# A change to a kernel

A Trainium2 kernel in Tile for eight cores. Each change is traced through the code before it is run; then its result is given, and at the end why.

## The inputs

From the reference program:

~~~python
D_MODEL = 1024
BATCH = 1
SEQ = 2048
DEPTH = 1
N_MEM = 256
RMS_EPS = 1e-6
RG_HEADS = 8
RG_HEAD_DIM = 64
RG_W = RG_HEADS * RG_HEAD_DIM
CONV_WIDTH = 4
LRU_C = 8.0
DA_HEADS = 4
DA_HEAD_DIM = 64
DA_V_DIM = 2 * DA_HEAD_DIM
DA_W = DA_HEADS * DA_V_DIM
LAYER_INDEX = 1
LAMBDA_INIT = 0.8 - 0.6 * math.exp(-0.3 * (LAYER_INDEX - 1))
Q_BLOCK = 128
XA_HEADS = 4
XA_HEAD_DIM = 128
XA_W = XA_HEADS * XA_HEAD_DIM
D_MIX = RG_W + DA_W + XA_W
IN_SPLITS = [RG_W, RG_W,
             DA_HEADS * 2 * DA_HEAD_DIM, DA_HEADS * 2 * DA_HEAD_DIM,
             DA_W, DA_W,
             XA_W, XA_W]
D_IN = sum(IN_SPLITS)
kernel_name = "hymba_style_rglru_diffattn_memxattn_layer"
_first_inputs = setup_float32
_narrow_inputs = setup_float32
~~~

The reference program's inputs, by name, type and shape, before any split over the cores:

~~~text
x: bfloat16 [1, 2048, 1024]
mem: bfloat16 [1, 256, 1024]
g_pre: bfloat16 [1024]
g_mem: bfloat16 [1024]
w_in: bfloat16 [1024, 4096]
w_mem_kv: bfloat16 [1024, 1024]
conv_w: bfloat16 [4, 512]
conv_b: bfloat16 [512]
w_rg_a: bfloat16 [8, 64, 64]
b_rg_a: bfloat16 [512]
w_rg_x: bfloat16 [8, 64, 64]
b_rg_x: bfloat16 [512]
lru_lambda: bfloat16 [512]
lambda_q1: bfloat16 [64]
lambda_k1: bfloat16 [64]
lambda_q2: bfloat16 [64]
lambda_k2: bfloat16 [64]
g_subln: bfloat16 [128]
w_out: bfloat16 [1536, 1024]
g_post: bfloat16 [1024]
~~~

## The kernel

This version passes the check below.

~~~python
import math
import ml_dtypes
import numpy as np
from concourse import bass, mybir
from concourse.replica_groups import get_cc_xor_peer_info
F32 = mybir.dt.float32
BF = mybir.dt.bfloat16
I32 = mybir.dt.int32
AF = mybir.ActivationFunctionType
OP = mybir.AluOpType
AX = mybir.AxisListType
ET = mybir.EngineType
POOL = ET.Pool
LAMBDA_INIT = 0.8 - 0.6 * math.exp(-0.3 * 0)
EPS = 1e-6
RGX, RGG, DQ, DK, DV, DG, XQ, XG = range(8)
SAFE_PROD = (8.0 * 60.0) ** 2
NEG = -1e30
def input_shard_spec():
    return {}
def kernel(tc, ins, outs):
    from contextlib import ExitStack
    nc = tc.nc
    out = outs[0]
    x, mem = ins["x"], ins["mem"]
    sp, act, dve, pe, pool = nc.sync, nc.scalar, nc.vector, nc.tensor, nc.gpsimd
    pid = nc.partition_id()
    h = pid // 2
    j = pid % 2
    ident_np = np.eye(128, dtype=np.float32)
    tri_np = np.triu(np.ones((128, 128), dtype=np.float32))
    neg_np = (1.0 - np.tril(np.ones((128, 128), dtype=np.float32))) * NEG
    cbf = nc.inline_tensor(np.concatenate([ident_np, tri_np, neg_np], axis=1).astype(ml_dtypes.bfloat16), name="cbf_tab")
    jt = np.zeros((8, 128, 4), dtype=np.float32)
    for r in range(8):
        jt[r, :, 0] = r % 2
        jt[r, :, 1] = 1 - r % 2
        jt[r, :, 2] = (1 - r % 2) * NEG
    jtab = nc.inline_tensor(jt, name="j_tab")
    with ExitStack() as es:
        big = es.enter_context(tc.sbuf_pool(name="big", bufs=1))
        wk = es.enter_context(tc.sbuf_pool(name="wk", bufs=2))
        def T(shape, dt, name):
            return big.tile(shape, dt, name=name)
        k_par = [T([128, 1024], BF, f"k_par{m}") for m in range(2)]
        v_par = T([128, 8, 130], BF, "v_par")
        tail_par = T([128, 8, 4], BF, "tail_par")
        carr = T([128, 2, 16], F32, "carr")
        kmax = T([128, 2, 2], F32, "kmax")
        yRA = T([128, 2, 4, 2, 128], BF, "yRA")
        yRD = [T([128, 4, 128], BF, f"yRD{c}") for c in range(2)]
        G = [T([128, 8, 1024], BF, f"G{c}") for c in range(2)]
        consts = T([128, 384], BF, "consts")
        ident, tri, negm = consts[:, 0:128], consts[:, 128:256], consts[:, 256:384]
        jv = T([128, 4], F32, "jv")
        w = T([128, 8, 8, 128], BF, "w")
        wkv = T([128, 8, 2, 128], BF, "wkv")
        wo = T([128, 12, 1024], BF, "wo")
        prow_g = T([16, 128], BF, "prow_g")
        prow = T([16, 128], BF, "prow")
        lamr = T([128, 4, 64], BF, "lamr")
        wga = T([128, 128], BF, "wga")
        wgx = T([128, 128], BF, "wgx")
        gpost = T([128, 1024], BF, "gpost")
        xres = T([128, 2, 1024], BF, "xres")
        early_cm = tc.sbuf_pool(name="early", bufs=1)
        early = early_cm.__enter__()
        xn = early.tile([128, 8, 1024], BF, name="xn")
        memn = T([128, 2, 1024], BF, "memn")
        xv = x[0].rearrange("(i j p) d -> p j i d", j=2, p=128)
        wv = ins["w_in"].rearrange("(k p) (g h f) -> p k h g f", p=128, g=8, h=4)
        def load_x(q):
            sp.dma_start(out=xn[:, 2 * q : 2 * q + 2, :], in_=xv[:, bass.ds(j, 1), 2 * q : 2 * q + 2, :].rearrange("p a i d -> p (a i) d"))
        def load_w(g):
            sp.dma_start(out=w[:, :, g, :], in_=wv[:, :, bass.ds(h, 1), g, :].rearrange("p k a f -> p k (a f)"))
        act.dma_start(out=consts[:], in_=cbf[:, :])
        act.dma_start(out=prow_g[0:8, :], in_=ins["g_pre"].rearrange("(k p) -> k p", p=128))
        act.dma_start(out=prow_g[8:16, :], in_=ins["g_mem"].rearrange("(k p) -> k p", p=128))
        wkvv = ins["w_mem_kv"].rearrange("(k p) (g h f) -> p k h g f", p=128, g=2, h=4)
        load_x(0)
        load_x(1)
        load_x(2)
        load_w(RGX)
        load_x(3)
        for g in (DK, DV, DQ):
            load_w(g)
        sp.dma_start(out=memn[:], in_=mem[0].rearrange("(b p) d -> p b d", p=128))
        for g in range(2):
            sp.dma_start(out=wkv[:, :, g, :], in_=wkvv[:, :, bass.ds(h, 1), g, :].rearrange("p k a f -> p k (a f)"))
        for g in (XQ, RGG, DG, XG):
            load_w(g)
        wov = ins["w_out"].rearrange("(k p) d -> p k d", p=128)
        xr = x[0].rearrange("(c h j p) d -> p c h j d", c=2, h=4, j=2)
        xr4 = x[0].rearrange("(t a j b p) d -> t p a j b d", t=4, a=2, j=2, b=2)
        def load_wo(k):
            pool.memset(wo[0:1, k, 0:1], 0.0)
            sp.dma_start(out=wo[:, k : k + 2, :], in_=wov[:, k : k + 2, :])
        def load_post():
            pool.memset(gpost[0:1, 0:1], 0.0)
            sp.dma_start(out=gpost[:], in_=ins["g_post"].rearrange("(a f) -> a f", a=1).broadcast_to([128, 1024]))
            sp.dma_start(out=xres[:, 0, :], in_=xr[:, 0, bass.ds(h, 1), bass.ds(j, 1), :].rearrange("p a b d -> p (a b d)"))
            for t in (2, 3):
                src = xr4[t, :, bass.ds(pid // 4, 1), bass.ds(j, 1), bass.ds(h % 2, 1), :].rearrange("p a j b d -> p (a j b d)")
                sp.dma_start(out=xres[64 * t - 128 : 64 * t - 64, 1, :], in_=src)
        pool.dma_start(out=jv[:], in_=jtab[bass.ds(pid, 1), :, :].rearrange("a p f -> (a p) f"))
        dve.memset(prow[:], 0.0)
        pool.dma_start(out=prow[0:4, :], in_=ins["conv_w"][:, bass.ds(h * 128, 128)])
        for n, nm in enumerate(["conv_b", "b_rg_a", "b_rg_x", "lru_lambda"]):
            pool.dma_start(out=prow[4 + n : 5 + n, :], in_=ins[nm].rearrange("(a f) -> a f", a=1)[:, bass.ds(h * 128, 128)])
        pool.dma_start(out=prow[8:9, :], in_=ins["g_subln"].rearrange("(a f) -> a f", a=1))
        dve.memset(wga[:], 0.0)
        dve.memset(wgx[:], 0.0)
        for t, nm in ((wga, "w_rg_a"), (wgx, "w_rg_x")):
            for e in range(2):
                pool.dma_start(out=t[64 * e : 64 * e + 64, 64 * e : 64 * e + 64], in_=ins[nm][bass.ds(h * 2 + e, 1), :, :].rearrange("a p f -> (a p) f"))
        for n, nm in enumerate(["lambda_q1", "lambda_k1", "lambda_q2", "lambda_k2"]):
            act.dma_start(out=lamr[:, n, :], in_=ins[nm].rearrange("(a f) -> a f", a=1).broadcast_to([128, 64]))
        eps_c = T([128, 1], F32, "eps_c")
        dve.memset(eps_c[:], EPS)
        c16 = T([128, 1], F32, "c16")
        dve.memset(c16[:], 0.0625)
        ind = T([128, 4], BF, "ind")
        dve.memset(ind[:], 0.0)
        dve.memset(ind[0:64, 0:1], 1.0)
        dve.memset(ind[64:128, 1:2], 1.0)
        dve.memset(ind[:, 2:3], 0.5 ** 0.5)
        ones3 = T([3, 1], BF, "ones3")
        dve.memset(ones3[:], 1.0)
        psS = es.enter_context(tc.psum_pool(name="psS", bufs=4))
        psO = es.enter_context(tc.psum_pool(name="psO", bufs=1))
        slots = {"n": 0, "all": True}
        def stile(dt=F32, n=512):
            slots["n"] += 1
            if slots["all"] and slots["n"] % 2:
                return psO.tile([128, n], dt, name="s_ps", tag=f"o{slots['n'] // 2 % 4}")
            return psS.tile([128, n], dt, name="s_ps", tag="s")
        hnT = T([128, 8, 1024], BF, "hnT")
        memT = T([128, 8, 256], BF, "memT")
        k_own = [T([128, 1024], BF, f"k_own{m}") for m in range(2)]
        v_own = T([128, 8, 130], BF, "v_own")
        tail_own = T([128, 8, 4], BF, "tail_own")
        qz = [T([128, 1024], BF, f"qz{m}") for m in range(2)]
        xqT = T([128, 1024], BF, "xqT")
        kmT = T([128, 256], BF, "kmT")
        vm = T([128, 2, 130], BF, "vm")
        sg = {g: T([128, 1024], BF, f"sg{g}") for g in (RGG, DG, XG)}
        rgx = T([128, 8, 132], BF, "rgx")
        yA = T([128, 2, 4, 2, 128], BF, "yA")
        yD = [T([128, 4, 128], BF, f"yD{c}") for c in range(2)]
        pool.memset(v_own[:, :, 128:130], 1.0)
        pool.memset(vm[:, :, 128:130], 1.0)
        for m in range(2):
            oh = slice(64 - 64 * m, 128 - 64 * m)
            for t in (k_own[m], k_par[m]):
                pool.memset(t[oh, :], 0.0)
                pool.memset(t[64 - 64 * m : 65 - 64 * m, :], 1.0)
            pool.memset(qz[m][oh, :], 0.0)
        ss = T([128, 16], F32, "ss")
        rst = T([128, 16], F32, "rst")
        pG = T([128, 16], F32, "pG")
        gpre, gmem = pG[:, 0:8], pG[:, 8:16]
        def blk(t, b0, n, f=128):
            return t.rearrange("p (b f) -> p b f", f=f)[:, b0 : b0 + n, :]
        def rsqrt_mean(o, s, n):
            act.activation(o, s, AF.Ln, scale=1.0 / n, bias=eps_c[:])
            act.activation(o, o, AF.Exp, scale=-0.5)
        def norm_stats(src, blks, base, late=False):
            hb = []
            for n, b in enumerate(blks):
                sq = wk.tile([128, 1024], BF, name="sqk", tag="sqk")
                col = ss[:, base + b : base + b + 1]
                if n % 2 and not late:
                    dve.scalar_tensor_tensor(sq[:], src[:, b, :], 1.0, src[:, b, :], OP.mult, OP.mult, accum_out=col)
                else:
                    act.activation(sq[:], src[:, b, :], AF.Square, accum_out=col)
                if n % 2:
                    rsqrt_mean(rst[:, base + b - 1 : base + b + 1], ss[:, base + b - 1 : base + b + 1], 1024)
                    for bb in (b - 1, b):
                        t = src[:, bb, :] if late else early.tile([128, 1024], BF, name="hn", tag="hn", bufs=4)
                        dve.tensor_scalar(t if late else t[:], src[:, bb, :], rst[:, base + bb : base + bb + 1], None, OP.mult)
                        hb.append(t)
            return hb
        def norm_tr(hb, dstT, g, col0, late=False):
            W = len(hb) * 128
            for dk in range(8):
                ps = stile(BF, 1024)
                for b, t in enumerate(hb):
                    pe.transpose(ps[:, b * 128 : b * 128 + 128], t[:, dk * 128 : dk * 128 + 128], ident)
                o = dstT[:, dk, col0 : col0 + W]
                if dk % 2 and not late:
                    act.activation(o, ps[:, 0:W], AF.Copy, scale=g[:, dk : dk + 1])
                else:
                    dve.tensor_scalar(o, ps[:, 0:W], g[:, dk : dk + 1], None, OP.mult)
        def projT(g, hf, tag=None):
            ps = psO.tile([128, 512], F32, name="g_ps", tag=tag) if tag else stile()
            for dk in range(8):
                pe.matmul(ps[:], w[:, dk, g, :], hnT[:, dk, hf * 512 : hf * 512 + 512], start=dk == 0, stop=dk == 7)
            return ps
        def gate_half(g, hf, ps=None):
            if ps is None or isinstance(ps, str):
                ps = projT(g, hf, ps)
            th = wk.tile([128, 512], BF, name="th", tag="th")
            act.activation(th[:], ps[:], AF.Tanh, scale=0.5)
            dve.scalar_tensor_tensor(sg[g][:, hf * 512 : hf * 512 + 512], th[:], 1.0, ps[:], OP.add, OP.mult)
        def gate(g):
            for hf in range(2):
                gate_half(g, hf)
        def proj_k(hf):
            cs = slice(hf * 512, hf * 512 + 512)
            ps = projT(DK, hf)
            act.copy(k_own[0][0:64, cs], ps[0:64, :])
            dve.tensor_copy(k_own[1][64:128, cs], ps[64:128, :])
        def proj_v(hf):
            ps = stile()
            for b in range(4):
                for dk in range(8):
                    pe.matmul(ps[:, b * 128 : b * 128 + 128], hnT[:, dk, (4 * hf + b) * 128 : (4 * hf + b) * 128 + 128], w[:, dk, DV, :], start=dk == 0, stop=dk == 7)
            dve.tensor_copy(v_own[:, 4 * hf : 4 * hf + 4, 0:128], blk(ps[:], 0, 4))
        def proj_x(hf):
            ps = projT(RGX, hf)
            act.copy(rgx[:, 4 * hf : 4 * hf + 4, 4:132], blk(ps[:], 0, 4))
            act.copy(tail_own[:, 4 * hf : 4 * hf + 4, :], blk(ps[:], 0, 4)[:, :, 124:128])
        es.enter_context(tc.manual_schedule())
        act.preload_act_table_set("natural_log_exp_and_others")
        pps = stile(BF, 1024)
        pe.transpose(pps[:, 0:16], prow_g[:], ident[0:16, 0:16])
        dve.tensor_copy(pG[:], pps[:, 0:16])
        hb = norm_stats(xn, (0, 1, 2, 3), 0)
        norm_tr(hb[0:2], hnT, gpre, 0)
        norm_tr(hb[2:4], hnT, gpre, 256)
        hb = norm_stats(xn, (4, 5, 6, 7), 0)
        proj_x(0)
        proj_k(0)
        norm_tr(hb[0:2], hnT, gpre, 512)
        norm_tr(hb[2:4], hnT, gpre, 768)
        early_cm.__exit__(None, None, None)
        rgp = es.enter_context(tc.sbuf_pool(name="rgp", bufs=1, reuse_waits="tile"))
        def R(shape, dt, name):
            return rgp.tile(shape, dt, name=name)
        proj_x(1)
        with tc.collective(
            replica_groups=[list(range(8))],
            shared_outs=[k_par[0][:], k_par[1][:], v_par[:], tail_par[:], carr[:], kmax[:], yRA[:], yRD[0][:], yRD[1][:], G[0][:], G[1][:]],
            sems=11,
        ) as cc:
            s_t, s_kv, s_c, s_a, s_y0, s_y1, s_y2, s_g0, s_g1, s_g2, s_g3 = cc.sems
            s_y = (s_y0, s_y1, s_y2)
            def arms():
                for arm in tc.SwitchCoreId([POOL], n=256):
                    def peer(x, arm=arm):
                        p = get_cc_xor_peer_info(arm.logical, x, node_id_4=arm.node_id_4)
                        return p, bin(p.peer_dma_mask).count("1")
                    yield arm, arm.logical % 8, peer
            def send(p, dst, src, sem):
                cc.remote_dma(dst, src, remote_sem=sem, pid=p.peer_pid, routing_id=p.peer_routing_id, dma_engine_mask=p.peer_dma_mask)
            for arm, me, peer in arms():
                p, n = peer(1)
                send(p, tail_par[:], tail_own[:], s_t)
                cc.wait_inc(s_t, n, acquire=[tail_par[:]])
            pT = T([128, 16], F32, "pT")
            pps = stile(BF, 1024)
            pe.transpose(pps[:, 0:16], prow[:], ident[0:16, 0:16])
            dve.tensor_copy(pT[:], pps[:, 0:16])
            cw = pT[:, 0:4]
            cb, ba, bx, lrl, gsub = (pT[:, 4 + n : 5 + n] for n in range(5))
            drv = T([128, 8], F32, "drv")
            ba2, bx2, m4sp, m512sp, gs4, lamn, m8sp = (drv[:, n : n + 1] for n in range(7))
            dve.tensor_scalar(ba2, ba, 0.5, None, OP.mult)
            dve.tensor_scalar(bx2, bx, 0.5, None, OP.mult)
            sp1 = T([128, 4], F32, "sp1")
            dve.tensor_scalar(sp1[:, 2:3], lrl, -1.0, 0.0, OP.mult, OP.max)
            dve.scalar_tensor_tensor(sp1[:, 0:1], sp1[:, 2:3], 2.0, lrl, OP.mult, OP.add)
            act.activation(sp1[:, 1:2], sp1[:, 0:1], AF.Exp, scale=-1.0)
            act.activation(sp1[:, 1:2], sp1[:, 1:2], AF.Ln, bias=1.0)
            dve.tensor_add(sp1[:, 3:4], sp1[:, 1:2], sp1[:, 2:3])
            dve.tensor_scalar(m4sp, sp1[:, 3:4], -4.0, None, OP.mult)
            dve.tensor_scalar(m8sp, sp1[:, 3:4], -8.0, None, OP.mult)
            dve.tensor_scalar(m512sp, sp1[:, 3:4], -512.0, None, OP.mult)
            dve.tensor_scalar(gs4, gsub, 0.5 * (1.0 - LAMBDA_INIT), None, OP.mult)
            lp = T([128, 2, 64], F32, "lp")
            ls = T([128, 2], F32, "ls")
            for n in range(2):
                dve.tensor_mul(lp[:, n, :], lamr[:, 2 * n, :], lamr[:, 2 * n + 1, :])
            dve.tensor_reduce(ls[:], lp[:], AX.X, OP.add)
            act.activation(ls[:], ls[:], AF.Exp)
            dve.tensor_sub(lamn, ls[:, 1:2], ls[:, 0:1])
            dve.tensor_scalar(lamn, lamn, -LAMBDA_INIT, None, OP.add)
            proj_k(1)
            tps = T([128, 9, 4], BF, "tps")
            dve.memset(tps[:, 0, :], 0.0)
            dve.tensor_copy(tps[:, 1:9, :], tail_par[:])
            hal = T([128, 8, 4], F32, "hal")
            dve.tensor_scalar(hal[:], tps[:, 0:8, :], jv[:, 1:2], None, OP.mult)
            dve.scalar_tensor_tensor(rgx[:, :, 0:4], tps[:, 1:9, :], jv[:, 0:1], hal[:], OP.mult, OP.add)
            xc = R([128, 8, 128], F32, "xc")
            xcb = R([128, 1024], BF, "xcb")
            dve.tensor_scalar(xc[:], rgx[:, :, 4:132], cw[:, 3:4], cb, OP.mult, OP.add)
            for k in (2, 1, 0):
                o = xc[:] if k else blk(xcb[:], 0, 8)
                dve.scalar_tensor_tensor(o, rgx[:, :, 1 + k : 129 + k], cw[:, k : k + 1], xc[:], OP.mult, OP.add)
            bq = T([128, 8], F32, "bq")
            nk = T([128, 8], F32, "nk")
            def norms2(pair, col):
                sk = wk.tile([128, 1024], BF, name="sqk", tag="sqk")
                for m in range(2):
                    hr = slice(64 * m, 64 * m + 64)
                    pool.tensor_mul(sk[hr, :], pair[m][hr, :], pair[m][hr, :])
                def mm():
                    ps = stile()
                    for b in range(8):
                        pe.matmul(ps[:, 2 * b : 2 * b + 2], sk[:, b * 128 : b * 128 + 128], ind[:, 0:2], start=True, stop=True)
                    dve.tensor_reduce(col, ps[:, 0:16].rearrange("p (b m) -> p m b", m=2), AX.X, OP.max)
                return mm
            def norms1(src, n, col):
                sk = wk.tile([128, 1024], BF, name="sqk", tag="sqk")
                pool.tensor_mul(sk[:, 0 : 128 * n], src, src)
                def mm():
                    ps = stile()
                    for b in range(n):
                        pe.matmul(ps[:, b : b + 1], sk[:, b * 128 : b * 128 + 128], ind[:, 2:3], start=True, stop=True)
                    dve.tensor_reduce(col, ps[:, 0:n], AX.X, OP.max)
                return mm
            mm_k = norms2(k_own, kmax[:, 0, :])
            hb = norm_stats(memn, (0, 1), 8, True)
            proj_v(0)
            proj_v(1)
            def proj_q(hf):
                ps = projT(DQ, hf)
                act.copy(qz[0][0:64, hf * 512 : hf * 512 + 512], ps[0:64, :])
                dve.tensor_copy(qz[1][64:128, hf * 512 : hf * 512 + 512], ps[64:128, :])
            proj_q(0)
            proj_q(1)
            norm_tr(hb, memT, gmem, 0, True)
            mm_k()
            load_wo(0)
            for arm, me, peer in arms():
                p, n = peer(1)
                for m in range(2):
                    hr = slice(64 * m, 64 * m + 64)
                    send(p, k_par[m][hr, :], k_own[m][hr, :], s_kv)
                send(p, v_par[:], v_own[:], s_kv)
                send(p, kmax[:, 1, :], kmax[:, 0, :], s_kv)
            mm_q = norms2(qz, bq[:, 0:2])
            load_wo(2)
            cown = T([128, 16], F32, "cown")
            def rg_gate(wg, b2, th):
                for hf in range(2):
                    ps = stile()
                    pe.matmul(ps[:], wg[:], xcb[:, hf * 512 : hf * 512 + 512], start=True, stop=True)
                    act.activation(th[:, hf * 512 : hf * 512 + 512], ps[:], AF.Tanh, scale=0.5, bias=b2)
            thr = R([128, 1024], F32, "thr")
            thi = R([128, 1024], BF, "thi")
            a = R([128, 8, 128], F32, "a")
            a2 = R([128, 1024], F32, "a2")
            u = R([128, 8, 128], F32, "u")
            hs = xc[:].rearrange("p b f -> p (b f)")
            af, uf = a[:].rearrange("p b f -> p (b f)"), u[:].rearrange("p b f -> p (b f)")
            rg_gate(wga, ba2, thr)
            rg_gate(wgx, bx2, thi)
            act.activation(a2[:], thr[:], AF.Exp, scale=m8sp, bias=m8sp)
            dve.scalar_tensor_tensor(uf, thi[:], 1.0, xcb[:], OP.add, OP.mult)
            dve.tensor_reduce(cown[:, 0:8], blk(thr[:], 0, 8), AX.X, OP.add)
            dve.tensor_scalar(a2[:], a2[:], 1.0 - 2.0 ** -24, None, OP.min)
            act.preload_act_table_set("natural_log_exp_and_others")
            ps = stile()
            for dk in range(8):
                pe.matmul(ps[:, 0:256], wkv[:, dk, 0, :], memT[:, dk, :], start=dk == 0, stop=dk == 7)
            act.copy(kmT[:], ps[:, 0:256])
            ps = stile()
            for b in range(2):
                for dk in range(8):
                    pe.matmul(ps[:, b * 128 : b * 128 + 128], memT[:, dk, b * 128 : b * 128 + 128], wkv[:, dk, 1, :], start=dk == 0, stop=dk == 7)
            act.copy(vm[:, :, 0:128], blk(ps[:], 0, 2))
            mm_m = norms1(kmT[:], 2, nk[:, 2:3])
            act.activation(a2[:], a2[:], AF.Ln, scale=-0.0625, bias=c16[:])
            act.activation(a2[:], a2[:], AF.Exp, scale=0.5)
            act.activation(af, thr[:], AF.Exp, scale=m4sp, bias=m4sp)
            act.activation(cown[:, 0:8], cown[:, 0:8], AF.Exp, scale=m4sp, bias=m512sp)
            act.preload_act_table_set("exp_and_others")
            for hf in range(2):
                ps = projT(XQ, hf)
                dve.tensor_copy(xqT[:, hf * 512 : hf * 512 + 512], ps[:])
                if not hf:
                    mm_q()
            mm_x = norms1(xqT[:], 8, bq[:, 2:3])
            a0 = T([128, 8, 1], F32, "a0")
            dve.tensor_mul(uf, uf, a2[:])
            dve.tensor_copy(a0[:], a[:, :, 0:1])
            dve.memset(a[:, :, 0:1], 0.0)
            dve.tensor_tensor_scan(hs, af, uf, 0.0, OP.mult, OP.add)
            dve.tensor_copy(cown[:, 8:16], blk(hs, 0, 8)[:, :, 127])
            for arm, me, peer in arms():
                cc.wait_inc(s_kv, 4 * peer(1)[1], acquire=[k_par[0][:], k_par[1][:], v_par[:], kmax[:, 1, :]])
            kx = T([3, 4], F32, "kx")
            kok = T([3, 1], BF, "kok")
            flag = T([1, 1], I32, "flag")
            def flag_maxima():
                dve.tensor_max(nk[:, 0:2], kmax[:, 0, :], kmax[:, 1, :])
                kqb = T([128, 2, 32], BF, "kqb")
                dve.memset(kqb[:], 0.0)
                dve.tensor_copy(kqb[:, 0, 0:3], nk[:, 0:3])
                dve.tensor_copy(kqb[:, 1, 0:3], bq[:, 0:3])
                tp = stile(BF, 1024)
                for n in range(2):
                    pe.transpose(tp[0:32, n * 128 : n * 128 + 128], kqb[:, n, :], ident)
                return tp
            def flag_check(tp):
                dve.tensor_reduce(kx[:, 0:2], tp[0:3, 0:256].rearrange("p (n f) -> p n f", f=128), AX.X, OP.max)
                dve.tensor_mul(kx[:, 2:3], kx[:, 0:1], kx[:, 1:2])
                dve.tensor_scalar(kok[:], kx[:, 2:3], SAFE_PROD, None, OP.is_lt)
                ps = stile()
                pe.matmul(ps[0:1, 0:1], ones3[:], kok[:], start=True, stop=True)
                act.copy(flag[:], ps[0:1, 0:1])
            def yA_parts(c, t):
                if c == 0:
                    return [(yA[:, 0, :, t, :], 0, 4, 128)]
                return [(yA[:, 1, :, t, 64 * e : 64 * e + 64], 8 + 4 * e, 4, 64) for e in range(2)]
            def rg_carry():
                cseq = T([128, 2, 8, 2], F32, "cseq")
                for k in range(2):
                    dve.tensor_copy(cseq[:, k, :, :], carr[:, :, 8 * k : 8 * k + 8].rearrange("p j b -> p b j"))
                cst = T([128, 18], F32, "cst")
                dve.memset(cst[:, 0:1], 0.0)
                dve.tensor_tensor_scan(cst[:, 1:17], cseq[:, 0, :, :].rearrange("p b j -> p (b j)"), cseq[:, 1, :, :].rearrange("p b j -> p (b j)"), 0.0, OP.mult, OP.add)
                cin = T([128, 8, 1], F32, "cin")
                cs2 = cst[:].rearrange("p (b j) -> p b j", j=2)
                dve.tensor_scalar(cin[:], cs2[:, 0:8, 0:1], jv[:, 1:2], None, OP.mult)
                dve.scalar_tensor_tensor(cin[:], cs2[:, 0:8, 1:2], jv[:, 0:1], cin[:], OP.mult, OP.add)
                dve.tensor_mul(cin[:], cin[:], a0[:])
                dve.tensor_add(u[:, :, 0:1], u[:, :, 0:1], cin[:])
            def rg_finish():
                dve.tensor_tensor_scan(hs, af, uf, 0.0, OP.mult, OP.add)
            def rg_gated():
                for o, lo, n, f in yA_parts(0, 0) + yA_parts(1, 0):
                    pool.tensor_mul(o, blk(hs, lo, n, f), blk(sg[RGG][:], lo, n, f))
            XS = 128.0 ** -0.5
            PX = [[T([128, 512], BF, f"PX{c}{m}") for m in range(2)] for c in range(2)]
            def xattn_parts(c):
                P = PX[c]
                ox = wk.tile([128, 4, 128], BF, name="ox", tag="ox")
                def probs():
                    for m in range(2):
                        ps = stile()
                        pe.matmul(ps[:], kmT[:, m * 128 : m * 128 + 128], xqT[:, c * 512 : c * 512 + 512], start=True, stop=True)
                        act.activation(P[m][:], ps[:], AF.Exp, scale=XS)
                def probs_safe():
                    for q in range(4):
                        ps = stile()
                        pe.matmul(ps[:, 0:256], xqT[:, c * 512 + q * 128 : c * 512 + q * 128 + 128], kmT[:], start=True, stop=True)
                        mx = wk.tile([128, 1], F32, name="mx", tag="mx")
                        dve.tensor_reduce(mx[:], ps[:, 0:256], AX.X, OP.max)
                        dve.tensor_scalar(mx[:], mx[:], -XS, None, OP.mult)
                        pq = wk.tile([128, 256], BF, name="pq", tag="pq")
                        act.activation(pq[:], ps[:, 0:256], AF.Exp, scale=XS, bias=mx[:])
                        pt = stile(BF, 1024)
                        for m in range(2):
                            pe.transpose(pt[:, m * 128 : m * 128 + 128], pq[:, m * 128 : m * 128 + 128], ident)
                        for m in range(2):
                            dve.tensor_copy(P[m][:, q * 128 : q * 128 + 128], pt[:, m * 128 : m * 128 + 128])
                def weighted():
                    for qq in range(2):
                        o = stile()
                        for q in range(2):
                            for m in range(2):
                                pe.matmul(o[:, q * 129 : q * 129 + 129], P[m][:, (2 * qq + q) * 128 : (2 * qq + q) * 128 + 128], vm[:, m, 0:129], start=m == 0, stop=m == 1)
                        rx = wk.tile([128, 2], F32, name="rx", tag="rx")
                        dve.reciprocal(rx[:], o[:, 0:258].rearrange("p (q f) -> p q f", f=129)[:, :, 128])
                        o3 = o[:, 0:258].rearrange("p (q f) -> p q f", f=129)[:, :, 0:128]
                        dve.tensor_mul(ox[:, 2 * qq : 2 * qq + 2, :], o3, rx[:].unsqueeze(2).broadcast_to([128, 2, 128]))
                def gated():
                    tp = stile(BF, 1024)
                    for q in range(4):
                        pe.transpose(tp[:, q * 128 : q * 128 + 128], ox[:, q, :], ident)
                    for o, lo, n, f in yA_parts(c, 1):
                        dve.scalar_tensor_tensor(o, blk(tp[:], lo - c * (512 // f), n, f), 0.5, blk(sg[XG][:], lo, n, f), OP.mult, OP.mult)
                return probs, probs_safe, weighted, gated
            xa = [xattn_parts(c) for c in range(2)]
            gate(RGG)
            mm_x()
            mm_m()
            tp = flag_maxima()
            xa[0][0]()
            xa[1][0]()
            flag_check(tp)
            xg0 = projT(XG, 0, "o3")
            slots["all"] = False
            for arm, me, peer in arms():
                tot = 0
                for xx in (0, 1):
                    p, n = peer(xx)
                    send(p, carr[:, me % 2, :], cown[:], s_c)
                    tot += n
                cc.wait_inc(s_c, tot, acquire=[carr[:]])
            for k in (8, 10, 4, 6):
                load_wo(k)
            load_post()
            fv = nc.values_load(flag[:], engines=[ET.PE, ET.Activation, ET.DVE], min_val=0, max_val=3)
            with tc.If(fv < 3):
                for c in range(2):
                    xa[c][1]()
                for m in range(2):
                    row = 64 - 64 * m
                    zt = wk.tile([128, 1024], BF, name="zt", tag="sqk")
                    dve.memset(zt[:], 0.0)
                    for b in range(8):
                        mx4 = wk.tile([128, 8], F32, name="mx4", tag="mx4")
                        dve.memset(mx4[:], NEG)
                        for s, kk in ((0, k_own[m]), (1, k_par[m])):
                            for g0 in range(0, b + 1, 4):
                                nb = min(4, b + 1 - g0)
                                ps = stile()
                                pe.matmul(ps[:, 0 : nb * 128], qz[m][:, b * 128 : b * 128 + 128], kk[:, g0 * 128 : (g0 + nb) * 128], start=True, stop=True)
                                full = nb if g0 + nb <= b else nb - 1
                                slot = 4 * s + 2 * (g0 // 4)
                                if full:
                                    dve.tensor_reduce(mx4[:, slot : slot + 1], ps[:, 0 : full * 128], AX.X, OP.max)
                                if full < nb:
                                    dg = wk.tile([128, 128], F32, name="dg", tag="dg")
                                    pd = ps[:, full * 128 : full * 128 + 128]
                                    if s == 0:
                                        dve.tensor_add(dg[:], pd, negm)
                                    else:
                                        dve.tensor_scalar(dg[:], pd, jv[:, 2:3], None, OP.add)
                                    dve.tensor_reduce(mx4[:, slot + 1 : slot + 2], dg[:], AX.X, OP.max)
                        mm = wk.tile([128, 1], F32, name="mm", tag="mm")
                        dve.tensor_reduce(mm[:], mx4[:], AX.X, OP.max)
                        dve.tensor_scalar(zt[:, b * 128 + row : b * 128 + row + 1], mm[:], -1.0, None, OP.mult)
                    tp = stile(BF, 1024)
                    for b in range(8):
                        pe.transpose(tp[:, b * 128 : b * 128 + 128], zt[:, b * 128 : b * 128 + 128], ident)
                    dve.tensor_copy(qz[m][row : row + 1, :], tp[row : row + 1, :])
            oT = blk(thr[:], 0, 8)
            ob = blk(xcb[:], 0, 8)
            s1 = T([128, 16], F32, "s1")
            def combine(q, O):
                last = q >= 6
                r = wk.tile([128, 2], F32, name="r", tag="r")
                t = wk.tile([128, 128], F32, name="t", tag="t")
                osq = wk.tile([128, 128], F32, name="osq", tag="osq")
                o = oT[:, q, :]
                dve.reciprocal(r[:], O[:, 0:258].rearrange("p (q f) -> p q f", f=129)[:, :, 128])
                if last:
                    act.activation(t[:], O[:, 0:128], AF.Copy, scale=r[:, 0:1])
                else:
                    dve.tensor_scalar(t[:], O[:, 0:128], r[:, 0:1], None, OP.mult)
                dve.tensor_scalar(r[:, 1:2], r[:, 1:2], lamn, None, OP.mult)
                dve.scalar_tensor_tensor(o, O[:, 129:257], r[:, 1:2], t[:], OP.mult, OP.add)
                if last:
                    act.activation(osq[:], o, AF.Square, accum_out=s1[:, q : q + 1])
                else:
                    dve.scalar_tensor_tensor(osq[:], o, 1.0, o, OP.mult, OP.mult, accum_out=s1[:, q : q + 1])
            def norm(q0, n):
                rsqrt_mean(s1[:, 8 + q0 : 8 + q0 + n], s1[:, q0 : q0 + n], 128)
                for q in range(q0, q0 + n):
                    dve.tensor_scalar(ob[:, q, :], oT[:, q, :], s1[:, 8 + q : 9 + q], None, OP.mult)
            def gated(q0, n):
                tp = stile(BF, 1024)
                for q in range(n):
                    pe.transpose(tp[:, q * 128 : q * 128 + 128], ob[:, q0 + q, :], ident)
                dve.scalar_tensor_tensor(yD[q0 // 4][:, q0 % 4 : q0 % 4 + n, :], blk(tp[:], 0, n), gs4, blk(sg[DG][:], q0, n), OP.mult, OP.mult)
            def scores(t, i, s):
                off = max(i - 2 * t, 0) * 128
                W = 256 - off
                kk = k_own if s == 0 else k_par
                P = wk.tile([128, 512], BF, name="P1", tag="P1", bufs=8)
                S = stile()
                for m in range(2):
                    pe.matmul(S[:, m * W : m * W + W], kk[m][:, i * 128 : i * 128 + 128], qz[m][:, t * 256 + off : t * 256 + 256], start=True, stop=True)
                act.activation(P[:, 0 : 2 * W], S[:, 0 : 2 * W], AF.Exp, scale=0.125)
                if i >= 2 * t:
                    d = P[:, 0 : 2 * W].rearrange("p (m w) -> p m w", m=2)[:, :, 0:128]
                    if s == 0:
                        (pool if t == 1 else dve).tensor_mul(d, d, tri.unsqueeze(1).broadcast_to([128, 2, 128]))
                    else:
                        (pool if t == 1 else dve).tensor_scalar(d, d, jv[:, 0:1], None, OP.mult)
                return P
            def values(t, O, i, s, P):
                v = v_own if s == 0 else v_par
                q0 = max(i - 2 * t, 0)
                W = 256 - 128 * q0
                for q in range(q0, 2):
                    for m in range(2):
                        lo = m * W + (q - q0) * 128
                        pe.matmul(O[q][:, m * 129 : m * 129 + 129], P[:, lo : lo + 128], v[:, i, 0:129], start=i == 0 and s == 0 and m == 0, stop=i == 2 * t + q and s == 1, skip_group_check=True)
            AHEAD = 6
            NORM_LAG, GATE_LAG = 3, 6
            def dattn(extra, after):
                units = [(t, i, s) for t in range(4) for i in range(2 * t + 2) for s in (0, 1)]
                events = [(at, n, f) for n, (at, f) in enumerate(extra)]
                Ps, Os = {}, {}
                total = len(units) + AHEAD
                for n in range(total):
                    if n < len(units):
                        Ps[n] = scores(*units[n])
                    for _, _, f in sorted((e for e in events if e[0] == n), key=lambda e: e[1]):
                        f()
                    p = n - AHEAD
                    if p >= 0:
                        t, i, s = units[p]
                        if t not in Os:
                            Os[t] = [psO.tile([128, 512], F32, name=f"o{q}", tag=f"o{2 * (t % 2) + q}") for q in range(2)]
                        values(t, Os[t], i, s, Ps.pop(p))
                        if s == 1 and i >= 2 * t:
                            combine(i, Os[t][i - 2 * t])
                            if i % 2 and t:
                                q0, nq = ((0, 4), (4, 2), (6, 2))[t - 1]
                                events += [
                                    (n + NORM_LAG, len(events), lambda q0=q0, nq=nq: norm(q0, nq)),
                                    (n + GATE_LAG, len(events) + 1, lambda q0=q0, nq=nq: gated(q0, nq)),
                                    (n + GATE_LAG, len(events) + 2, lambda t=t: after(t)),
                                ]
                for _, _, f in sorted((e for e in events if e[0] >= total), key=lambda e: (e[0], e[1])):
                    f()
            def exchange_A():
                for arm, me, peer in arms():
                    for c in range(2):
                        for hx in range(4):
                            p, n = peer(2 * hx)
                            send(p, yRA[:, c, me // 2, :, :], yA[:, c, (me // 2) ^ hx, :, :], s_a)
                    cc.wait_inc(s_a, 2 * sum(peer(2 * hx)[1] for hx in range(4)), acquire=[yRA[:]])
            def exchange(k):
                for arm, me, peer in arms():
                    for hx in range(4):
                        p, n = peer(2 * hx)
                        hh = (me // 2) ^ hx
                        if k == 0:
                            send(p, yRD[0][:, me // 2, :], yD[0][:, hh, :], s_y[0])
                        else:
                            e = k - 1
                            send(p, yRD[1][:, me // 2, 64 * e : 64 * e + 64], yD[1][:, 2 * e + hh // 2, 64 * (hh % 2) : 64 * (hh % 2) + 64], s_y[k])
            def received(k, peer):
                dst = yRD[0][:] if k == 0 else yRD[1][:, :, 64 * k - 64 : 64 * k]
                cc.wait_inc(s_y[k], sum(peer(2 * hx)[1] for hx in range(4)), acquire=[dst])
            def outproj_A(c, hf, ps, types=(0, 1)):
                for t in types:
                    for hh in range(4):
                        pe.matmul(ps[:], yRA[:, c, hh, t, :], wo[:, 8 * t + hh, hf * 512 : hf * 512 + 512], start=t + hh == 0, stop=False, skip_group_check=True)
            def outproj_D(k, hf, ps):
                pr = RANGES[k]
                for hh in range(4):
                    pe.matmul(ps[pr, :], yRD[min(k, 1)][:, hh, pr], wo[:, 4 + hh, hf * 512 : hf * 512 + 512], start=False, stop=hh == 3, skip_group_check=True)
            RANGES = (slice(0, 128), slice(0, 64), slice(64, 128))
            t1s = [wk.tile([128, 1024], BF, name="t1", tag="sqk") for _ in range(2)]
            ov0 = out[0].rearrange("(c r p) d -> c p r d", c=2, r=8)
            ov1 = out[0].rearrange("(t r p) d -> t p r d", t=4, r=8)
            class Finish:
                def __init__(self, k):
                    self.k, self.c, self.pr = k, min(k, 1), RANGES[k]
                    self.sy = wk.tile([128, 4], F32, name="sy", tag="sy", bufs=3)
                    self.t1 = t1s[self.c]
                    self.y = [None, None]
                def square(self, hf, ps):
                    sq = wk.tile([128, 512], BF, name="sq", tag="sq")
                    y = wk.tile([128, 512], F32, name="yg", tag="yg")
                    act.activation(sq[self.pr, :], ps[self.pr, :], AF.Square, accum_out=self.sy[self.pr, hf : hf + 1])
                    if hf:
                        self.total()
                    dve.tensor_mul(y[self.pr, :], ps[self.pr, :], gpost[self.pr, hf * 512 : hf * 512 + 512])
                    self.y[hf] = y
                def total(self):
                    sy = self.sy[self.pr, :]
                    dve.tensor_add(sy[:, 2:3], sy[:, 0:1], sy[:, 1:2])
                def scale(self):
                    sy = self.sy[self.pr, :]
                    act.activation(sy[:, 3:4], sy[:, 2:3], AF.Ln, scale=1.0 / 1024, bias=eps_c[self.pr, :])
                    act.activation(sy[:, 3:4], sy[:, 3:4], AF.Exp, scale=-0.5)
                def emit(self, hf):
                    pr, t1 = self.pr, self.t1
                    cs = slice(hf * 512, hf * 512 + 512)
                    dve.scalar_tensor_tensor(t1[pr, cs], self.y[hf][pr, :], self.sy[pr, 3:4], xres[pr, self.c, cs], OP.mult, OP.add)
                def gather(self, p, me, hf, sem):
                    cs = slice(hf * 512, hf * 512 + 512)
                    slot = me if self.k == 0 else me // 4 * 4 + me % 2 * 2 + me // 2 % 2
                    send(p, G[self.c][self.pr, slot, cs], self.t1[self.pr, cs], sem)
                def gathered(self, peer, me, hfs, sem):
                    if me == 0:
                        cs = slice(hfs[0] * 512, hfs[-1] * 512 + 512)
                        cc.wait_inc(sem, len(hfs) * sum(peer(xx)[1] for xx in range(8)), acquire=[G[self.c][self.pr, :, cs]])
                def store(self, cols, ranks=slice(0, 8), eng=sp):
                    src = G[self.c][self.pr, ranks, cols]
                    dst = ov1[self.k + 1] if self.k else ov0[0]
                    eng.dma_start(out=dst[:, ranks, cols], in_=src, cond=pid == 0)
            f = [Finish(k) for k in range(3)]
            cur = {}
            extra = []
            def burst0(hf, part):
                if part == 0:
                    cur[hf] = stile()
                if part < 2:
                    outproj_A(0, hf, cur[hf], (part,))
                else:
                    outproj_D(0, hf, cur[hf])
                    f[0].square(hf, cur[hf])
            def send0():
                for arm, me, peer in arms():
                    p, n = peer(me)
                    for hf in range(2):
                        f[0].gather(p, me, hf, s_g0)
                    received(1, peer)
                    f[0].gathered(peer, me, (0, 1), s_g0)
                f[0].store(slice(0, 1024), slice(0, 4))
            def send1():
                for arm, me, peer in arms():
                    p, n = peer(me)
                    for hf in range(2):
                        f[1].gather(p, me, hf, s_g1)
            tok = T([1, 64], F32, "tok")
            tok2 = T([1, 64], F32, "tok2")
            def after(t):
                exchange(t - 1)
                if t == 1:
                    for arm, me, peer in arms():
                        received(0, peer)
            extra += [
                (0, lambda: gate_half(XG, 0, xg0)),
                (1, xa[0][2]),
                (2, lambda: gate_half(XG, 1, "o2")),
                (3, xa[1][2]),
                (4, lambda: gate_half(DG, 0, "o3")),
                (6, lambda: gate_half(DG, 1, "o2")),
                (6, lambda: act.preload_act_table_set("natural_log_exp_and_others")),
                (7, xa[0][3]),
                (1, rg_carry),
                (2, rg_finish),
                (9, xa[1][3]),
                (12, rg_gated),
                (12, exchange_A),
            ]
            for hf in range(2):
                for part in range(3):
                    extra.append((26 + 3 * hf + part, lambda hf=hf, part=part: burst0(hf, part)))
            extra += [(33, f[0].scale), (34, lambda: f[0].emit(0)), (35, lambda: f[0].emit(1)), (36, send0)]
            pp = [None, None]
            def tail_A(hf, types):
                pp[hf] = pp[hf] or psO.tile([128, 512], F32, name="pp", tag=f"o{hf}")
                outproj_A(1, hf, pp[hf], types)
            extra.append((47, lambda: tail_A(0, (0, 1))))
            extra.append((47, lambda: tail_A(1, (0,))))
            dattn(extra, after)
            pool.memset(tok[:], 0.0)
            sp.dma_start(out=tok2[:], in_=tok[:])
            f[0].store(slice(0, 1024), slice(4, 8))
            tail_A(1, (1,))
            for hf in range(2):
                outproj_D(1, hf, pp[hf])
                f[1].square(hf, pp[hf])
            f[1].scale()
            f[1].emit(0)
            f[1].emit(1)
            for arm, me, peer in arms():
                received(2, peer)
            send1()
            for hf in range(2):
                outproj_D(2, hf, pp[hf])
                f[2].square(hf, pp[hf])
            f[2].scale()
            for arm, me, peer in arms():
                f[1].gathered(peer, me, (0, 1), s_g1)
            f[1].store(slice(0, 1024))
            for hf, sem in ((0, s_g2), (1, s_g3)):
                f[2].emit(hf)
                for arm, me, peer in arms():
                    p, n = peer(me)
                    f[2].gather(p, me, hf, sem)
                    f[2].gathered(peer, me, (hf,), sem)
                f[2].store(slice(hf * 512, hf * 512 + 512))
~~~

## The check

Each version is built for the chip and then run in the instruction-level simulator with its race detector on. The run must end, and the outputs must be finite and agree with the reference within bounds. A version can fail by a data race, a semaphore race, a deadlock, NaN or inf, wrong values, a read of memory that it has not written, or a refusal by the build. The simulator fills memory that was never written with NaN and refuses most reads of bytes that still belong to an earlier tile. Tile gives a tile its slot at its first write; tiles of one tag take their slots in the order in which the code first writes them, while other ready work may be reordered; a deadlock over slots is found when the kernel is built. The race detector takes semaphore waits and drains, with what follows from them, as order. Queue order serves between TensorE's matmuls and transposes, except in the row-tile case below; on another engine it does not order a compute instruction's write after an earlier compute instruction's read, whatever the distance. It also counts as data races, when nothing orders them, two engines on one PSUM bank and 32-partition quadrant, reads included; two matmuls from different row tiles of one tiling mode into one bank and quadrant; and two Pool instructions in which different Q7 cores both read or both write the same 16 partitions, the cores being counted from each operand's start partition. A wait on an engine's compute instruction covers its earlier compute instructions. Most reads of SBUF or PSUM bytes last written under another tensor's name are refused, padding included.

## Change 1, to the kernel above

~~~diff
--- before.py
+++ after.py
@@ -199,12 +199,13 @@
         def gate_half(g, hf, ps=None):
             if ps is None or isinstance(ps, str):
                 ps = projT(g, hf, ps)
+            gate_out(g, hf, ps, gate_tanh(ps))
+        def gate_tanh(ps):
             th = wk.tile([128, 512], BF, name="th", tag="th")
             act.activation(th[:], ps[:], AF.Tanh, scale=0.5)
+            return th
+        def gate_out(g, hf, ps, th):
             dve.scalar_tensor_tensor(sg[g][:, hf * 512 : hf * 512 + 512], th[:], 1.0, ps[:], OP.add, OP.mult)
-        def gate(g):
-            for hf in range(2):
-                gate_half(g, hf)
         def proj_k(hf):
             cs = slice(hf * 512, hf * 512 + 512)
             ps = projT(DK, hf)
@@ -410,7 +411,7 @@
                 dve.tensor_scalar(kok[:], kx[:, 2:3], SAFE_PROD, None, OP.is_lt)
                 ps = stile()
                 pe.matmul(ps[0:1, 0:1], ones3[:], kok[:], start=True, stop=True)
-                act.copy(flag[:], ps[0:1, 0:1])
+                dve.tensor_copy(flag[:], ps[0:1, 0:1])
             def yA_parts(c, t):
                 if c == 0:
                     return [(yA[:, 0, :, t, :], 0, 4, 128)]
@@ -475,13 +476,18 @@
                         dve.scalar_tensor_tensor(o, blk(tp[:], lo - c * (512 // f), n, f), 0.5, blk(sg[XG][:], lo, n, f), OP.mult, OP.mult)
                 return probs, probs_safe, weighted, gated
             xa = [xattn_parts(c) for c in range(2)]
-            gate(RGG)
+            rgg = []
+            for hf in range(2):
+                ps = projT(RGG, hf)
+                rgg.append((RGG, hf, ps, gate_tanh(ps)))
             mm_x()
             mm_m()
             tp = flag_maxima()
             xa[0][0]()
             xa[1][0]()
             flag_check(tp)
+            for r in rgg:
+                gate_out(*r)
             xg0 = projT(XG, 0, "o3")
             slots["all"] = False
             for arm, me, peer in arms():
~~~

### Trace

1. The hunks in diff order.
 - `gate_half` is split into `gate_tanh` (allocates `th`, wk tag "th", two slots; ACT reads the PSUM tile) and `gate_out` (DVE reads `th` and the same PSUM tile, writes `sg[g]`). The helper `gate` is removed.
 - `flag_check` writes `flag` (I32, [1,1]) with `dve.tensor_copy` instead of `act.copy`, from `ps[0:1, 0:1]`.
 - `gate(RGG)` becomes two `projT(RGG, hf)` calls with `gate_tanh`, and the results are kept in `rgg`.
 - The two `gate_out` calls run after `flag_check(tp)`, before `xg0 = projT(XG, 0, "o3")`.

2. Helper split. For the remaining callers, `gate_half(XG, ...)` and `gate_half(DG, ...)`, the call `gate_out(g, hf, ps, gate_tanh(ps))` evaluates `gate_tanh` first, so the instructions and their order match the old body. The only printed call of `gate` was `gate(RGG)`, and it is replaced, so no name is left dangling.

3. The flag copy. The source is fp32 in PSUM, the destination is a 4-byte SBUF element, and there is one PSUM input. The Trainium skill's PSUM page lets VectorE read PSUM at any dtype on an element boundary. The matmul of `ones3` with `kok` writes the element before it is read. `nc.values_load(flag[:], ...)` still follows a write of `flag` under that name. The value is an integer from 0 to 3, so the conversion is exact. This operand change is legal. It does, however, put on DVE an instruction that depends on PE, and its place in DVE order matters in step 7.

4. The `th` tiles. The pool gives the tag two slots. The first trip takes one and the second takes the other, and both are held until the two `gate_out` calls. Are there other "th" writers in between? `mm_x`, `mm_m`, `flag_maxima`, `probs` and `flag_check` allocate none. The next is `gate_half(XG, 0, xg0)` inside `dattn`, after the readers. This closes.

5. PSUM tags next. `stile` raises `slots["n"]`; odd numbers go to psO with tag `o{n // 2 % 4}` (one slot each), even ones to psS tag "s" (four slots). The count runs as follows.
 - First `pps` is 1; two `norm_tr` calls with eight each reach 17.
 - `proj_x(0)` is 18 and `proj_k(0)` is 19.
 - Two more `norm_tr` calls reach 35; `proj_x(1)` is 36.
 - The second `pps` is 37; `proj_k(1)` is 38; `proj_v` takes 39 and 40; `proj_q` takes 41 and 42.
 - `norm_tr` for `memT` reaches 50; `mm_k` is 51; the two `rg_gate` calls reach 55.
 - The `kmT` tile is 56 and the `vm` tile is 57.
 - XQ half 0 is 58, `mm_q` is 59, XQ half 1 is 60.

 So RGG half 0 is 61, tag `o2` (30 % 4 = 2), and RGG half 1 is 62, tag "s".

6. What is allocated while 61 and 62 are still to be read by `gate_out`?
 - `mm_x`: 63, tag `o3`.
 - `mm_m`: 64, "s".
 - `flag_maxima`: 65, tag `o0`.
 - `xa[0][0]()`: 66 "s", 67 tag `o1`.
 - `xa[1][0]()`: 68 "s", 69 tag `o2` (34 % 4 = 2).
 - `flag_check`: 70, "s".

 Tile 69 needs the only slot of `o2`, and that slot still belongs to tile 61. In the old code both readers of 61 stood before `mm_x`, so `o2` was free by tile 69. For "s", the live tile is 62, and 64, 66 and 68 stand between it and 70. If a free slot is taken, 64's is available once `mm_m`'s reduce has run; if rotation is strict, 70 waits for `gate_out` of half 1 too. The finding does not need that point.

7. Does the wait for `o2` close into a cycle? The lines concerned, by engine in code order:
 - PE: the matmul of `xa[1][0]` with m = 1 (tile 69), then `pe.matmul(ps[0:1, 0:1], ones3[:], kok[:], ...)` (tile 70), then `projT(XG, 0, "o3")`.
 - DVE: the reduce of `tp`, the product, `is_lt` into `kok`, `dve.tensor_copy(flag[:], ps[0:1, 0:1])`, then `gate_out` for half 0, then half 1.

 Tile 69's matmul waits for the release of tile 61, which needs `gate_out` for half 0. That stands on DVE behind the `flag` copy. The copy waits for the matmul into tile 70, which stands on PE behind the matmul into tile 69. The circle is closed: PE(69) to DVE(gate_out 0) to DVE(flag copy) to PE(70) to PE(69). Even `act.copy` in place of the DVE copy would have left `gate_out` free to run after `is_lt`; the second hunk supplies the link that closes the circle.

8. Could a scheduler break it by moving `gate_out` for half 0 ahead of the flag copy? Its data are ready as soon as its Tanh is done, so a free reordering could. But `es.enter_context(tc.manual_schedule())` is entered before all of this code, and the kernel's hand interleaving in `dattn` by unit number rests on code order being kept. Read so, DVE keeps the written order and the slot is never freed. What exactly that call fixes is not printed, which leaves some room for a pass.

9. Remaining places. The `o3` slot for `xg0` is free: tile 63 is read by `mm_x`'s reduce, long before. `sg[RGG]` is next read in `rg_gated` at unit 12, after `gate_out`. The write of `sg` remains on DVE and its reader on Pool is a tracked dependency. No semaphore or remote send is touched.

10. Weighing. The operand change, the `th` slots and the `sg` read all close. The one fault is the `o2` slot: tile 69 asks for the bank that tile 61 holds until a DVE instruction placed behind a consumer of later PE work. With code order kept, it arises on every schedule and is found at build as a deadlock over slots. The forecast is a deadlock, with the doubt resting on how strictly the manual schedule keeps code order.

Verdict before the run: it deadlocks (chance of passing: 12 in 100).

### Result

The version deadlocked.

~~~text
concourse.bass_interp.DeadlockException: Deadlock detected!
Tile s_ps_2588 (needed by I-2589, InstMatmult from kernel.py::445) is waiting for a slot of tag 'o2' of pool 'psO' (bufs=1); all of that tag's slots are held by s_ps_2535.
If the tiles on a line above must be live at the same time, raise bufs= for their tag or give some of them another tag.
Core 0, ins I-2590, InstActivation from kernel.py::446 deadlocked waiting for instruction I-2589, InstMatmult from kernel.py::445 to complete in instruction I-2590
Core 0, ins I-2595, InstMatmult from kernel.py::413 deadlocked waiting for instruction I-2589, InstMatmult from kernel.py::445 to start in instruction I-2595
Core 0, ins I-2596, InstTensorCopy from kernel.py::414 deadlocked waiting for instruction I-2595, InstMatmult from kernel.py::413 to complete in instruction I-2596
Core 0, ins I-2597, InstTensorScalarPtr from kernel.py::208 deadlocked waiting for instruction I-2596, InstTensorCopy from kernel.py::414 to start in instruction I-2597
Core 0, ins I-2598, InstTensorScalarPtr from kernel.py::208 deadlocked waiting for instruction I-2597, InstTensorScalarPtr from kernel.py::208 to start in instruction I-2598
Core 0, ins I-2600, InstMatmult from kernel.py::197 deadlocked waiting for instruction I-2595, InstMatmult from kernel.py::413 to start in instruction I-2600
Core 0, ins I-2601, InstMatmult from kernel.py::197 deadlocked waiting for instruction I-2600, InstMatmult from kernel.py::197 to start in instruction I-2601
Core 0, ins I-2602, InstMatmult from kernel.py::197 deadlocked waiting for instruction I-2601, InstMatmult from kernel.py::197 to start in instruction I-2602
Core 0, ins I-2604, InstMatmult from kernel.py::197 deadlocked waiting for instruction I-
~~~

## Trying a fix

Step 7 found it: s_ps_2588 is tile 69, s_ps_2535 tile 61, I-2595 the flag matmul, I-2596 the flag copy, I-2597 the blocked `gate_out`. The message is cut after I-2604. Tile 69 must follow `gate_out`; moving `xa[1][0]()` supplies that and keeps the flag first.

~~~diff
--- before.py
+++ after.py
@@ -485,8 +485,8 @@
             tp = flag_maxima()
             xa[0][0]()
-            xa[1][0]()
             flag_check(tp)
             for r in rgg:
                 gate_out(*r)
+            xa[1][0]()
             xg0 = projT(XG, 0, "o3")
             slots["all"] = False
~~~

`flag_check` now takes tile 68, the fourth of 62, 64, 66, 68 in tag "s", so it needs no slot of the held tiles even under strict rotation. Tiles 69 (`o2`) and 70 ("s") follow both `gate_out` calls, whose inputs depend on nothing later. `o3` is free for `xg0`. `PX[1]` is read only inside `dattn`. The remaining risk is a fault that the build stop hid, such as in the flag copy; it weighs little. Chance of passing: 91 in 100.

The patched version passed the check.

The run confirms that the slot circle is gone and that no second fault stood behind it; the patched version was not run on a chip. The patch cures the fault and keeps all hunks of the change. It gives up the second score pair ahead of the flag work. "Tile 69 must follow `gate_out`" holds only while both tiles share `o2`. Another tag of `psO` for RGG half 0 would not help by itself, since calls 63, 65 and 67 ask for `o3`, `o0` and `o1` before `gate_out`, and the four slots of "s" take the other four PSUM banks. By the code order, leaving the flag copy as `act.copy` would also open the circle; that was not run.

## Why change 1 failed

A tag of `psO` has one slot, and under the manual schedule each engine keeps code order, so a tile's last reader must not stand behind work that needs a later tile of the same tag. The rule comes from `bufs=1`, the code and the message. Before the change, `gate(RGG)` put both reads of each RGG tile ahead of `mm_x()`, so `o2` was free in time.

On a chip. The build stops while the instructions are being ordered, so no program exists and nothing reaches a chip.

The trace in hindsight. Steps 5 to 7 decided it: the call numbers, the shared tag and the PE to DVE circle hold. Step 7 also holds, by the code order, where it says that the second hunk supplies the closing link: with `act.copy`, nothing ahead of `gate_out` on DVE would need the matmul into tile 70. Step 8's doubt, whether `tc.manual_schedule()` keeps code order, was a guess; the first result settles it, since one DVE instruction waits for the one before it to start. Step 6's strict rotation of tag "s" was left open. The place of `flag_check` in the patched version does not test it, because there `flag_check` takes call 68, the fourth of 62, 64, 66 and 68.

To carry over. When a change delays the last reader of a tile under a manual schedule, count the allocations of its tag up to the new reader and check whether one needs the slot that the tile still holds while the reader, or work ahead of it in its engine's queue, waits on work behind that allocation.
